# A change to a kernel

A Trainium2 kernel in raw Bass for eight cores. Each change is traced through the code before it is run; then its result is given, and at the end why.

## The inputs

From the reference program:

~~~python
D_MODEL = 1024
BATCH = 4
SEQ = 8192
DEPTH = 1
N_MEM = 256
HEAD_DIM = 64
N_ATTN_HEADS = 8
N_MEM_HEADS = 4
POOL_WINDOWS = (2, 4, 8, 16)
N_POOL_GROUPS = 4
POOL_GROUP_DIM = 64
D_ATTN = N_ATTN_HEADS * HEAD_DIM
D_POOL = N_POOL_GROUPS * POOL_GROUP_DIM
D_XMEM = N_MEM_HEADS * HEAD_DIM
D_MIX = D_ATTN + D_POOL + D_XMEM
D_IN = 3 * D_ATTN + D_POOL + D_XMEM
DILATED = ((128, 1), (512, 4), (2048, 16))
BLK = 128
D_FF = 4 * D_MODEL
EPS = 1e-6
kernel_name = 'hymba_dilated_pool_memory_layer'
def setup_inputs(seed: int = 0) -> dict:
    key = jax.random.key(seed)
    ks = jax.random.split(key, 13)
    def nrm(k, shape, fan_in):
        return jax.random.normal(k, shape, jnp.float32) * (fan_in ** -0.5)
    def gain(k, shape):
        return 1.0 + 0.1 * jax.random.normal(k, shape, jnp.float32)
    return {
        'x': jax.random.normal(ks[0], (BATCH, SEQ, D_MODEL), jnp.float32),
        'mem': jax.random.normal(ks[1], (BATCH, N_MEM, D_MODEL), jnp.float32),
        'g_mix': gain(ks[2], (DEPTH, D_MODEL)),
        'w_in': nrm(ks[3], (DEPTH, D_MODEL, D_IN), D_MODEL),
        'g_mem': gain(ks[4], (DEPTH, D_MODEL)),
        'w_mem_kv': nrm(ks[5], (DEPTH, D_MODEL, 2 * D_XMEM), D_MODEL),
        'w_pool': nrm(ks[6], (DEPTH, N_POOL_GROUPS, POOL_GROUP_DIM, POOL_GROUP_DIM), POOL_GROUP_DIM),
        'pool_scale': gain(ks[7], (DEPTH, D_POOL)),
        'w_out': nrm(ks[8], (DEPTH, D_MIX, D_MODEL), D_MIX),
        'g_ffn': gain(ks[9], (DEPTH, D_MODEL)),
        'w_ff1': nrm(ks[10], (DEPTH, D_MODEL, D_FF), D_MODEL),
        'w_ff2': nrm(ks[11], (DEPTH, D_FF, D_MODEL), D_FF),
        'g_final': gain(ks[12], (D_MODEL,)),
    }
~~~

## The kernel

This version passes the check below. Parts that the changes do not touch are left out, as marked.

~~~python
import itertools
import numpy as np
from contextlib import ExitStack
import concourse.bass as bass
import concourse.mybir as mybir
from concourse.bass_utils import run_bass_kernel_spmd
F32 = mybir.dt.float32
BF16 = mybir.dt.bfloat16
AF = mybir.ActivationFunctionType
ALU = mybir.AluOpType
D = 1024
SEQ = 8192
NB = 4
TOK = 512
NHALO = 4
NOWN = 8
EPS = 1e-6
NRING = 4
KSLOTS = 5
NTMP = 3
NHB = 4
NX1 = 7
P_KVM = 0
P_WIN = 1
P_WOUT = 5
P_FF1 = 7
P_FF2 = 15
NPIECES = 23
FFN_ORDER = [("ff1", 0), ("ff2", 0), ("ff1", 1), ("ff2", 1), ("ff1", 2), ("ff2", 2), ("ff1", 3), ("ff2", 3)]
SLOPES = [2.0 ** -(h + 1) for h in range(8)]
NT = NHALO + NOWN
NPB = 6
NSTAT = 8
HSLOT = {0: 0, 1: 1, 3: 2, 2: 3}
def proj_order(j):
    if j < NHALO - 1:
        return [1, 2]
    if j == NHALO - 1:
        return [1, 2, 3]
    return [0, 1, 3, 2] if j == NHALO else [0, 1, 2, 3]
def pe_transposed(which, j):
    if which == "M":
        return True
    if which == "A":
        return j < NHALO + 3
    return not NHALO + 2 <= j < NT - 1
def attention_batches():
    pairs = []
    for a in range(4):
        pairs += [((2 * a, p), (2 * a + 1, p)) for p in range(7)]
    for a in range(2):
        pairs += [((8 + 2 * a, k), (9 + 2 * a, k)) for k in range(2)]
    return pairs
def score_fronts(j):
    pairs = attention_batches()
    fronts = []
    for a in range(4):
        p = pairs[7 * a:7 * a + 7]
        fronts += [p[0:1], p[1:3], p[3:5], p[5:7]]
    return fronts + [pairs[28:30], pairs[30:32]]
FRONTS = {j: score_fronts(j) for j in range(NHALO, NHALO + NOWN)}
def last_part(hd, part):
    return part == (6 if hd < 8 else 1)
def pool_steps(j):
    out = []
    for ch in range(2):
        out.append(("s1", ch))
        out.append(("s2", ch))
        if ch == 1:
            out += [("s4", ch), ("s8", ch)]
        if j == NHALO:
            out += [("fixlo", ch), ("fixhi", ch)]
        out += [("dlo", ch), ("dhi", ch)]
    out.append(("margin", 0))
    return out
def work_order():
    w = []
    halo_issued = [4]
    def halo_row():
        n = halo_issued[0]
        if n < 4 * NHALO + 10:
            w.append(("row", n))
            halo_issued[0] += 1
    ring_next = [4]
    def ring():
        n = ring_next[0]
        if n < len(RING_SEQ):
            w.append(("ring", n))
            ring_next[0] += 1
    def a_hb(j, c):
        w.append(("hb", "A", j, c))
        if j <= NHALO + 1:
            halo_row()
        elif c < 2:
            w.append(("xa", j, c + 2))
    def m_hb(c):
        w.append(("hb", "M", 0, c))
        halo_row()
    def a_sq(j, c):
        w.append(("sq", "A", j, c))
    def a_tr(j, c):
        w.append(("tr", "A", j, c))
    def stage_c(j):
        w.extend(("vd1", j, b) for b in ([3] if j == NHALO - 1 else range(4)))
    def halo_hooks(j):
        n = j + 1
        if j == NHALO - 1:
            return {0: lambda: w.extend([("sq", "M", 0, 0), ("sq", "M", 0, 1)]), 1: lambda: m_hb(0),
                    2: lambda: (w.append(("tr", "M", 0, 0)), m_hb(1), a_sq(n, 0)),
                    3: lambda: (w.append(("tr", "M", 0, 1)), a_hb(n, 0), a_sq(n, 1)),
                    4: lambda: (a_tr(n, 0), a_hb(n, 1)), 5: lambda: a_sq(n, 2),
                    6: lambda: (a_tr(n, 1), a_hb(n, 2)), 7: lambda: a_sq(n, 3),
                    8: lambda: (a_tr(n, 2), a_hb(n, 3))}
        return {0: lambda: a_sq(n, 0), 1: lambda: (a_hb(n, 0), a_sq(n, 1)), 2: lambda: a_tr(n, 0),
                3: lambda: (a_hb(n, 1), a_sq(n, 2)), 4: lambda: a_tr(n, 1),
                5: lambda: (a_hb(n, 2), a_sq(n, 3)), 6: lambda: a_tr(n, 2), 7: lambda: a_hb(n, 3)}
    def own_hooks(j):
        p = j - 1
        return {1: lambda: w.extend([("hb", "J", p, 3), ("tr", "J", p, 0)]), 4: lambda: w.append(("tr", "J", p, 1)),
                6: lambda: w.append(("tr", "J", p, 2)), 8: lambda: w.append(("tr", "J", p, 3))}
    def projections(j, hooks):
        gi = 0
        for pi in proj_order(j):
            for ol in range(2 if pi == 3 and j < NHALO else 4):
                if gi in hooks:
                    hooks[gi]()
                gi += 1
                w.append(("proj", j, pi, ol))
            if j > NHALO:
                ring()
            if j >= NHALO and pi == 2:
                stage_c(j)
    def out_projection(j):
        for tc in range(4):
            for ch in range(2):
                w.append(("wout", j, tc, ch))
            if tc == 0 and NHALO < j < NT - 1:
                final_rows(j - 1, 3)
            w.append(("sq", "J", j, tc))
            if tc >= 1:
                w.append(("hb", "J", j, tc - 1))
        ring()
        ring()
    def final_rows(j, tc):
        w.append(("out", j, tc))
        if j + 1 < NT - 1 and tc == 0:
            w.append(("x1", j + 1, 3))
    def keep(j, k):
        if j == NHALO and cast_entry(FFN_ENTRY + k):
            w.append(("keepff", FFN_ENTRY + k))
# ... lines 151 to 160 left out
        tc, ch = (n % 4, n // 4) if q == 3 else (n // 2, n % 2)
# ... lines 162 to 180 left out
    def flush():
        while posts:
            w.append(posts.pop(0))
    def attention_items(j):
        items, waiting, backs, n_exps = [], [], 0, 0
        for n in range(len(FRONTS[j]) + 1):
            item = []
            if n < len(FRONTS[j]):
                item.append(("scores", j, n))
                waiting += FRONTS[j][n]
            items.append((1.2, item))
            for i, pair in enumerate([None] + (FRONTS[j][n - 1] if n >= 1 else [])):
                if pair is not None:
                    item = [("pv", j, *key) for key in pair]
                    extra = 1.5 if pair[0][1] == 0 and n > 1 else 0.0
                    items.append(((0.6 if i == 1 else 1.2) + extra, item))
                    backs += 1
                while waiting and n_exps < backs + NPB // 2:
                    item.append(("exps", j, waiting.pop(0)))
                    n_exps += 1
                if pair is not None and last_part(*pair[0]):
                    item.append(("norm", j, pair[0][0] // 2))
        return items
    def attention(item):
        for step in item:
            if step[0] == "pv" and step[3] == 0:
                flush()
            w.append(step)
            if step[0] == "norm":
                posts.append(("post", *step[1:]))
    def proj(j, pi, ol):
        w.append(("proj", j, pi, ol))
        if j == NHALO + 1 and ol == 3:
            ring()
    def first_projections():
        j = NHALO
        n = j + 1
        hooks = {0: lambda: a_sq(n, 0), 1: lambda: (a_hb(n, 0), a_sq(n, 1)), 2: lambda: a_tr(n, 0),
                 3: lambda: (a_hb(n, 1), a_sq(n, 2)), 4: lambda: a_tr(n, 1),
                 5: lambda: (a_hb(n, 2), a_sq(n, 3)), 6: lambda: a_tr(n, 2), 7: lambda: a_hb(n, 3)}
        for gi, (pi, ol) in enumerate([(2, 0), (2, 1), (2, 2), (2, 3), (3, 0), (3, 1), (0, 0), (1, 0)]):
            hooks[gi]()
            proj(j, pi, ol)
            if (pi, ol) == (2, 3):
                stage_c(j)
        a_tr(n, 3)
    def first_slot():
        j = NHALO
        items = attention_items(j)
        share = list(itertools.accumulate(weight for weight, _ in items))
        fronts = [k for k, (_, item) in enumerate(items) if item and item[0][0] == "scores"]
        at = [share[k] / share[-1] for k in fronts] + [1.0]
        dense = [[("proj", j, 0, 1), ("proj", j, 1, 1), ("memkv", 0), ("memkv", 1), ("memkv", 2), ("memkv", 3)],
                 [("proj", j, 0, 2), ("proj", j, 1, 2), ("proj", j + 1, 0, 0), ("proj", j + 1, 1, 0), ("proj", j, 3, 2)],
                 [("proj", j, 0, 3), ("proj", j, 1, 3), ("proj", j + 1, 0, 1), ("proj", j + 1, 1, 1), ("proj", j, 3, 3)],
                 [("proj", j + 1, 0, 2), ("proj", j + 1, 1, 2), ("proj", j + 1, 3, 0), ("proj", j + 1, 3, 1)],
                 [("proj", j + 1, 0, 3), ("proj", j + 1, 1, 3)]]
        fills = []
        for a, steps in enumerate(dense):
            lo, hi = at[4 * a], at[4 * a + 4] if a < 4 else 1.0
            fills += [(lo + (hi - lo) * i / len(steps), step) for i, step in enumerate(steps)]
        pool = [("pool", j, k) for k in range(len(pool_steps(j)))]
        for k, (_, item) in enumerate(items):
            while fills and share[k] >= fills[0][0] * share[-1]:
                flush()
                step = fills.pop(0)[1]
                if step[0] == "proj":
                    proj(*step[1:])
                else:
                    w.append(step)
                if step == ("memkv", 3):
                    w.extend(("x1", j, tc) for tc in range(4))
                    w.append(("gains",))
            attention(item)
            if pool and k > fronts[1] + 8:
                w.append(pool.pop(0))
        assert not fills and not pool
        w.extend([("xa", j + 2, 0), ("xa", j + 2, 1)])
        w.append(("banks", "wide", 2))
        proj(j + 1, 3, 2)
        flush()
        proj(j + 1, 3, 3)
        w.extend(("fold", i, ch) for i in range(2) for ch in range(2))
        w.extend(("foldkeep", i) for i in range(2))
        out_projection(j)
        for r in range(4):
            if r == 1:
                w.extend([("hb", "J", j, 3), ("tr", "J", j, 0)])
            elif r > 1:
                w.append(("tr", "J", j, r - 1))
            proj(j + 1, 2, r)
        stage_c(j + 1)
        w.append(("tr", "J", j, 3))
    def mixed_slot(j):
        last = j == NT - 1
        items = attention_items(j)
        n_items = len(items)
        share = list(itertools.accumulate(weight for weight, _ in items))
        n_mix = 50 if last else 58
        pool = [("pool", j, k) for k in range(len(pool_steps(j)))]
        ai = 0
        for g in range(64):
            if last and g == 56:
                w.append(("banks", "wide", 2))
                out_projection(j)
                w.append(("banks", "narrow", 1))
            if g % 16 < 8:
                flush()
            feed_forward(j - 1, g)
            flush()
            if last and 57 <= g < 61:
                if g == 57:
                    w.append(("hb", "J", j, 3))
                w.append(("tr", "J", j, g - 57))
            if g == 30:
                w.extend(("x1", j, tc) for tc in range(4 if last else 3))
            while ai < n_items and share[ai] * n_mix <= (g + 1) * share[-1] + 1e-6:
                attention(items[ai][1])
                ai += 1
                if pool and ai % 2 == 0:
                    w.append(pool.pop(0))
            if not last:
                c = g // 14
                if c < 4:
                    if g % 14 == 2:
                        a_sq(j + 1, c)
                    if g % 14 == 4:
                        a_hb(j + 1, c)
                    if g % 14 == 7:
                        a_tr(j + 1, c)
                        if c == 3 and j + 2 < NT:
                            w.extend([("xa", j + 2, 0), ("xa", j + 2, 1)])
            if g == 46:
                w.extend(pool)
                pool = []
        flush()
# ... lines 317 to 347 left out
def ring_sequence():
    ffn = []
    for q in range(4):
        ffn += [P_FF1 + 2 * q, P_FF1 + 2 * q + 1, P_FF2 + 2 * q, P_FF2 + 2 * q + 1]
    seq = []
    for j in range(NHALO, NT):
        if j != NHALO + 1:
            seq += [P_WIN + i for i in proj_order(j)]
        if j == NT - 1:
            seq += ffn[:-2] + [P_WOUT, P_WOUT + 1] + ffn[-2:]
        else:
            seq += (ffn if j > NHALO else []) + [P_WOUT, P_WOUT + 1]
    return seq + ffn
RING_SEQ = ring_sequence()
FFN_ENTRY = RING_SEQ.index(P_FF1)
N_EARLY = 6
def cast_entry(n):
    return FFN_ENTRY + N_EARLY <= n < FFN_ENTRY + 16
def pieces_of(step):
    kind = step[0]
    if kind == "proj":
        return [P_WIN + step[2]]
    if kind == "wout":
        return [P_WOUT + step[3]]
    if kind == "ff1":
        return [P_FF1 + 2 * step[2] + step[3] // 4]
    if kind == "ff2":
        return [P_FF2 + 6 + step[4]] if step[2] == 3 else [P_FF2 + 2 * step[2], P_FF2 + 2 * step[2] + 1]
    return []
class Once:
    def __init__(self, engine):
        self.engine = engine
        self.seen = {}
    def wait_ge(self, sem, value):
        if value > self.seen.get(id(sem), 0):
            self.engine.wait_ge(sem, value)
            self.seen[id(sem)] = value
def build_nc():
    nc = bass.Bass("TRN2", target_bir_lowering=False, dynamic_dma_scratch_size=4096)
    def din(name, shape, dtype=F32):
        return nc.dram_tensor(name, shape, dtype, kind="ExternalInput").ap()
# ... lines 389 to 402 left out
    outd = nc.dram_tensor("out", [NOWN * TOK, D], F32, kind="ExternalOutput").ap()
    sc = nc.dram_tensor("wscratch", [NPIECES, 128, 4096], BF16).ap()
    with ExitStack() as es:
        def sb(name, shape, dtype):
            return es.enter_context(nc.sbuf_tensor(name, shape, dtype))
        def psum(name, shape, dtype):
            return es.enter_context(nc.psum_tensor(name, shape, dtype))
        def sem(name):
            return es.enter_context(nc.semaphore(name))
        ring = [sb(f"ring{i}", [128, 4096], BF16) for i in range(NRING)]
        KT = sb("KT", [128, 4, KSLOTS * TOK], BF16)
        Vd1 = sb("Vd1", [128, 5, 4 * 192], BF16)
        Vd4 = sb("Vd4", [128, KSLOTS, 4, 4 * 192], BF16)
        aT = sb("aT", [128, 8, TOK], BF16)
        QA = sb("QA", [128, 4, TOK], BF16)
        qmA = sb("qmA", [128, 2, TOK], BF16)
        U = sb("U", [128, 2, 16 + TOK], F32)
# ... lines 420 to 426 left out
        x1 = [sb(f"x1_{i}", [128, D], F32) for i in range(NX1)]
        hbs = [sb(f"hb{i}", [128, D], BF16) for i in range(NHB)]
        hT = sb("hT", [128, 8, TOK], BF16)
# ... lines 430 to 436 left out
        wpool_s = sb("wpool_s", [128, 2, 128], BF16)
        csm_t = sb("csm_t", [128, 8], F32)
# ... lines 439 to 445 left out
        s_consts, s_kvm = sem("consts_in"), sem("kvm_in")
        s_whalo = {pi: sem(f"whalo_in{pi}") for pi in range(4)}
        s_conv = [sem(f"piece_converted{i}") for i in range(NPIECES)]
        s_ring = [sem(f"ring_in{i}") for i in range(NRING)]
        s_cast = [sem(f"ring_cast_in{i}") for i in range(NRING)]
        s_fold = [sem(f"fold_kept{i}") for i in range(2)]
        s_vd1 = [sem(f"vd1_in{i}") for i in range(5)]
        s_tr = [sem(f"hb_transposed{i}") for i in range(NHB)]
        s_xa = [sem(f"xa_in{i}") for i in range(2)]
# ... lines 455 to 459 left out
        mm_done, sc_done, pv_done, tp_done = sem("mm_done"), sem("sc_done"), sem("pv_done"), sem("tp_done")
        stat_done, exp_done, rc_done = sem("stat_done"), sem("exp_done"), sem("rc_done")
        relu_done, v_done, wpool_done, fold_done = sem("relu_done"), sem("v_done"), sem("wpool_done"), sem("fold_done")
# ... lines 463 to 472 left out
        def tick(s, by=1):
            total[id(s)] = total.get(id(s), 0) + by
            return total[id(s)]
        mm_at, freed_at, bank_of = {}, {}, {}
# ... lines 477 to 482 left out
        piece_slot = {}
        x1_at, ones_at, v_at, fin_at, proj_at = {}, {}, {}, {}, {}
        pool_at, vd1_at, q3_at = {}, {}, {}
        MMB = mm + scp
# ... lines 487 to 489 left out
        def next_bank(step, event):
            b = MMB[n_of["mm"] % wide]
            n_of["mm"] += 1
            bank_of[step] = b
            freed_at[step] = free_bank.get(id(b))
            free_bank[id(b)] = event
        def next_tmp(key, event):
            i = n_of["tmp"] % NTMP
            n_of["tmp"] += 1
            tmp_of[key] = tmp[i]
            tmp_free[key] = free_tmp.get(i)
            free_tmp[i] = event
        def new_row(key, buf, s):
            row_of[key] = buf
            row_at[key] = (s, tick(s, 16))
            row_free[key] = free_row.get(id(buf))
        def x1_buffer(j, tc):
            if j == NT - 1 and tc == 3:
                return xa[0], s_xap[0], s_outx
            i = (4 * j + tc) % NX1
            return x1[i], (s_x1 if j <= NHALO + 2 else s_x1p)[i], s_out[i]
# ... lines 511 to 514 left out
        for n, piece in enumerate(RING_SEQ):
# ... lines 516 to 519 left out
        for step in order:
# ... lines 521 to 647 left out
            if kind in ("proj", "wout", "ff1", "ff2"):
# ... lines 649 to 653 left out
                    n = ring_now[piece]
                    piece_slot[step, piece] = (n % NRING, ring_at[n])
                    ring_last[n] = mm_at[step]
                done = {"proj": step[-1] == 3, "wout": a[1] == 3 if kind == "wout" else False,
                        "ff1": step[-1] % 4 == 3,
                        "ff2": kind == "ff2" and (a[2] == 3 if a[1] == 3 else (a[2], a[3]) == (3, 1))}[kind]
                if done and not (kind == "proj" and a[0] <= NHALO):
                    for piece in pieces_of(step):
                        del ring_now[piece]
        last_proj = {j: max(mm_at[s] for s in mm_at if s[0] == "proj" and s[1] == j) for j in range(NT)}
# ... lines 664 to 668 left out
        def h_buffer(j):
            return h2T if j % 2 == 1 or j > NHALO else hT
        def t_dest(which, j, c):
            if which == "M":
                return aT[:, :, c * 128:(c + 1) * 128]
            return (h_buffer(j) if which == "A" else hT)[:, :, c * 128:(c + 1) * 128]
        def norm_source(which, j, c):
            if which == "A":
                row = ("row", 4 * j + c + (2 if j >= NHALO else 0)) if j <= NHALO + 1 else ("xa", j, c)
                return row_of[row], row_at[row]
            if which == "M":
                return row_of["row", 4 * NHALO + c], row_at["row", 4 * NHALO + c]
            if which == "J":
                return x1_buffer(j, c)[0], (x1_done, x1_at["wout", j, c, 1])
            return x1_buffer(j, c)[0], (x1_done, x1_at["ff2", j, 3, c, 1])
        def by_residue(ap):
            return ap.rearrange("p (c r) -> p r c", r=4)
        def v_view(ap, chunks):
            return ap.rearrange("p (c s d) -> p c s d", c=chunks, s=3)
        def mask_of(hd, part):
            if part < 5:
                return E16[:, hd, (0, 1, 2, 2, 3)[part], :].unsqueeze(1).to_broadcast([128, 4, 128])
            return E1[:, hd, :, :].unsqueeze(1).to_broadcast([128, 2, 2, 128])
        def tensor_engine():
            pe = Once(nc.tensor)
            def group(step, out_ap, pairs):
                if freed_at[step] is not None:
                    pe.wait_ge(*freed_at[step])
                for i, (l, r) in enumerate(pairs):
                    ins = nc.tensor.matmul(out_ap, lhsT=l, rhs=r, start=(i == 0), stop=(i == len(pairs) - 1))
                ins.then_inc(mm_done, 1)
            def score_matmuls(j, hd, part):
                p0 = 64 * (hd % 2)
# ... lines 702 to 705 left out
                Q = QA[p0:p0 + 64, pr, :]
                if part < 5:
                    slot = (j - part) % KSLOTS
                    K = KT[p0:p0 + 64, pr, slot * TOK:(slot + 1) * TOK].rearrange("p (a s) -> p a s", s=4)
# ... lines 710 to 719 left out
            for step in order:
# ... lines 721 to 778 left out
                elif kind == "pv":
# ... lines 780 to 783 left out
                    P = P_of[a]
# ... lines 785 to 813 left out
                    ins.then_inc(pv_done, 1)
                elif kind == "fold":
                    i, ch = a
                    slot, landed = piece_slot[("wout", NHALO, 0, i), P_WOUT + i]
                    pe.wait_ge(*landed)
                    pe.wait_ge(wpool_done, 2)
                    w = ring[slot][:].rearrange("p (k c) -> p k c", k=8)
                    group(step, bank_of[step][:], [(wpool_s[:, ch, :], w[:, 4 + ch, :])])
                elif kind == "wout":
                    j, tc, ch = a
                    slot, landed = piece_slot[step, P_WOUT + ch]
                    pe.wait_ge(*landed)
                    pe.wait_ge(y_done, y_at[j, 11])
                    pe.wait_ge(pool_done, pool_at[j, len(pool_steps(j)) - 2])
                    pe.wait_ge(fold_done, 4)
                    w = ring[slot][:].rearrange("p (k c) -> p k c", k=8)
                    group(step, bank_of[step][:], [(yT[:, k, tc * 128:(tc + 1) * 128], w[:, k, :]) for k in range(8)])
                elif kind == "ff1":
                    j, q, fl = a
                    slot, landed = piece_slot[step, P_FF1 + 2 * q + fl // 4]
                    pe.wait_ge(*landed)
                    for tc in range(4):
                        pe.wait_ge(*tr_at["J", j, tc])
# ... lines 837 to 839 left out
                elif kind == "ff2":
# ... lines 841 to 843 left out
                    for fl in range(8):
# ... lines 845 to 847 left out
                        else:
                            slot, landed = piece_slot[step, P_FF2 + 2 * q + fl // 4]
                            w = ring[slot][:].rearrange("p (f c) -> p f c", f=4)[:, fl % 4, ch * 512:(ch + 1) * 512]
                        pe.wait_ge(*landed)
                        pe.wait_ge(square_done, q3_at["ff1", j, q, fl])
                        ins = nc.tensor.matmul(bank_of[step][:], lhsT=aT[:, fl, tc * 128:(tc + 1) * 128], rhs=w,
                                               start=(fl == 0), stop=(fl == 7))
                    ins.then_inc(mm_done, 1)
        def scalar_engine():
            act = Once(nc.scalar)
            act.wait_ge(s_gmix, 48)
            for step in order:
# ... lines 860 to 875 left out
                elif kind == "proj" and a[1] == 2:
                    j, _, r = a
                    if step in ones_at:
                        act.wait_ge(ones_done, ones_at[step])
                    act.wait_ge(mm_done, mm_at[step])
                    nc.scalar.copy(out=v_view(Vd4[:, j % KSLOTS, r, :], 4)[:, :, 0::2, :],
                                   in_=bank_of[step][:].rearrange("p (c s d) -> p c s d", c=4, s=2)).then_inc(v_done, 1)
                elif kind == "exps":
                    j, pair = a
                    for key in pair:
                        k = (j, *key)
                        act.wait_ge(sc_done, sc_at[k])
                        if P_free[k] is not None:
                            act.wait_ge(pv_done, pv_at[P_free[k]])
                        bias = -32.0 * 16.0 * SLOPES[key[0]] if key[0] < 8 and key[1] == 3 else 0.0
                        nc.scalar.activation(out=P_of[k][:], in_=bank_of[k][:].rearrange("p (a b) -> p a b", a=4),
                                             func=AF.Exp, bias=bias).then_inc(exp_done, 1)
                elif kind == "norm":
                    j, pr = a
                    rc = tmp_of[step]
                    if tmp_free[step] is not None:
                        act.wait_ge(*tmp_free[step])
                    for hd in (2 * pr, 2 * pr + 1):
                        lo, up = 64 * (hd % 2), 64 - 64 * (hd % 2)
                        act.wait_ge(pv_done, pv_at[j, hd, 6 if hd < 8 else 1])
                        nc.scalar.activation(out=rc[lo:lo + 64, :], in_=bank_of["ob", j, hd][up:up + 64, :],
                                             func=AF.Ln).then_inc(rc_done, 1)
                    act.wait_ge(rc_done, rc_at[j, pr] - 1)
                    nc.scalar.activation(out=rc[:], in_=rc[:], func=AF.Exp, scale=-1.0).then_inc(rc_done, 1)
                elif kind == "fold":
                    i, ch = a
                    slot = piece_slot[("wout", NHALO, 0, i), P_WOUT + i][0]
                    if i == 0 and ch == 0:
                        act.wait_ge(s_consts, 48)
                        for c in range(2):
                            nc.scalar.activation(out=wpool_s[:, c, :], in_=aT[:, c, 256:512].bitcast(F32), func=AF.Copy,
                                                 scale=csm_t[:, 1 + c:2 + c]).then_inc(wpool_done, 1)
                    act.wait_ge(mm_done, mm_at[step])
                    nc.scalar.copy(out=ring[slot][:].rearrange("p (k c) -> p k c", k=8)[:, 4 + ch, :],
                                   in_=bank_of[step][:]).then_inc(fold_done, 1)
                elif kind == "ff1":
                    act.wait_ge(mm_done, mm_at[step])
                    if tmp_free[step] is not None:
                        act.wait_ge(*tmp_free[step])
                    nc.scalar.activation(out=tmp_of[step][:], in_=bank_of[step][:], func=AF.Relu).then_inc(relu_done, 1)
        def vector_engine():
            dve = Once(nc.vector)
            W = 16 + TOK
# ... lines 924 to 944 left out
            nc.vector.memset(vmA[:], 1.0).then_inc(init_done, 1)
            dve.wait_ge(init_done, 2)
            dve.wait_ge(s_gmix, 48)
            for step in order:
                kind, a = step[0], step[1:]
                if kind == "hb":
# ... lines 951 to 953 left out
                    if a[0] == "M":
                        dve.wait_ge(s_gmem, 16)
                    if a[0] == "J":
                        dve.wait_ge(s_gains, 32)
                    dve.wait_ge(stat_done, stat_at[a])
                    if hb_free[a] is not None:
                        dve.wait_ge(*hb_free[a])
                    nc.vector.scalar_tensor_tensor(out=hbs[hb_no[a] % NHB][:], in0=src[:], scalar=stat[:, 2, i:i + 1],
                                                   in1=gain[:], op0=ALU.mult, op1=ALU.mult).then_inc(hb_done, 1)
                elif kind == "tr" and pe_transposed(a[0], a[1]):
                    dve.wait_ge(tp_done, tp_at[a])
                    nc.vector.tensor_copy(out=t_dest(*a), in_=bank_of[step][:].bitcast(BF16).rearrange("p (k t) -> p k t", k=8)).then_inc(tpc_done, 1)
                elif kind == "proj":
                    j, pi, ol = a
                    if pi == 2:
                        if step in ones_at:
# ... lines 970 to 973 left out
                            else:
                                dve.wait_ge(pv_done, pv_at[j - 1, 7, 6] if j > NHALO else 0)
                                nc.vector.memset(ones, 1.0).then_inc(ones_done, 1)
                        continue
                    dve.wait_ge(mm_done, mm_at[step])
                    src = bank_of[step][:]
                    if pi == 0:
# ... lines 981 to 985 left out
                    elif ol < 2:
                        dve.wait_ge(pool_done, pool_at[step])
                        ins = nc.vector.tensor_copy(out=U[:, ol, 16:16 + TOK], in_=src)
                    else:
# ... lines 990 to 1005 left out
                elif kind == "exps":
                    j, pair = a
                    dve.wait_ge(s_consts, 48)
                    for key in pair:
# ... lines 1010 to 1012 left out
                        P = P_of[k][:] if key[1] < 5 else P_of[k][:].rearrange("p (a b) q -> p a b q", a=2)
                        dve.wait_ge(exp_done, exp_at[k])
                        nc.vector.tensor_tensor(out=P, in0=P, in1=mask_of(*key), op=ALU.mult).then_inc(mask_done, 1)
                elif kind == "post":
# ... lines 1017 to 1019 left out
                    for hd in (2 * pr, 2 * pr + 1):
                        lo = 64 * (hd % 2)
                        nc.vector.tensor_tensor(out=yT[lo:lo + 64, chunk, :], in0=bank_of["ob", j, hd][lo:lo + 64, :],
                                                in1=tmp_of["norm", j, pr][lo:lo + 64, :], op=ALU.mult).then_inc(y_done, 1)
                elif kind == "pool":
                    j, i = a
                    dve.wait_ge(proj_done, u_last[j])
                    dve.wait_ge(pool_done, pool_at[a] - 1)
                    if j > NHALO:
                        dve.wait_ge(mm_done, mm_at["wout", j - 1, 3, 1])
                    pool_op(j, *pool_steps(j)[i]).then_inc(pool_done, 1)
                elif kind in ("wout", "ff2"):
                    j, tc, ch = a[0], a[-2], a[-1]
                    rows = x1_buffer(j, tc)[0][:, ch * 512:(ch + 1) * 512]
                    if kind == "wout":
                        dve.wait_ge(*row_at["x1", j, tc])
                    else:
                        before = ("ff2", j, a[1] - 1, tc, ch) if a[1] else ("wout", j, tc, ch)
                        dve.wait_ge(x1_done, x1_at[before])
                    dve.wait_ge(mm_done, mm_at[step])
                    nc.vector.tensor_tensor(out=rows, in0=rows, in1=bank_of[step][:], op=ALU.add).then_inc(x1_done, 1)
                elif kind == "ff1":
                    rt = tmp_of[step]
                    dve.wait_ge(relu_done, q3_at[step])
                    nc.vector.tensor_tensor(out=aT[:, a[2], :], in0=rt[:], in1=rt[:], op=ALU.mult).then_inc(square_done, 1)
                elif kind == "out":
                    j, tc = a
                    i = stat_no["L", j, tc] % NSTAT
                    buf = x1_buffer(j, tc)[0]
                    dve.wait_ge(stat_done, stat_at["L", j, tc])
                    nc.vector.scalar_tensor_tensor(out=buf[:], in0=buf[:], scalar=stat[:, 2, i:i + 1], in1=gb_fin[:],
                                                   op0=ALU.mult, op1=ALU.mult).then_inc(fin_done, 1)
        def load_rows(e, queue, step):
            kind, j, c = step
            if (j <= NHALO + 2) != (queue == "sp"):
                return
            eng = nc.sync if queue == "sp" else nc.gpsimd
            if row_free[step] is not None:
                e.wait_ge(*row_free[step])
            src = xh[j * TOK:(j + 1) * TOK, :]
            src = src[c * 128:(c + 1) * 128, :] if kind == "xa" else src.rearrange("(c r) d -> r c d", r=4)[c]
            eng.dma_start(out=row_of[step][:], in_=src).then_inc(row_at[step][0], 16)
        def sync_engine():
            sp = Once(nc.sync)
            def halo_row(n):
                if row_free["row", n] is not None:
                    sp.wait_ge(*row_free["row", n])
                nc.sync.dma_start(out=row_of["row", n][:], in_=halo_rows[n]).then_inc(row_at["row", n][0], 16)
            halo_row(0)
            nc.sync.dma_start(out=gb_mix[:], in_=gbs[0]).then_inc(s_gmix, 16)
            halo_row(1)
            nc.sync.dma_start(out=csm_t[:], in_=csm[:, :]).then_inc(s_gmix, 16)
            nc.sync.dma_start(out=cpc_t[:], in_=cpc[:, :, :]).then_inc(s_gmix, 16)
            halo_row(2)
            halo_row(3)
            sp.wait_ge(s_whalo[1], 16)
            for step in order:
                kind, a = step[0], step[1:]
# ... lines 1078 to 1081 left out
                elif kind == "gmem":
                    nc.sync.dma_start(out=x1[0][:], in_=gbs[3]).then_inc(s_gmem, 16)
                elif kind == "gains":
                    nc.sync.dma_start(out=gb_ffn[:], in_=gbs[1]).then_inc(s_gains, 16)
                    nc.sync.dma_start(out=gb_fin[:], in_=gbs[2]).then_inc(s_gains, 16)
                elif kind == "keep":
                    sp.wait_ge(s_whalo[a[0]], 16)
                    nc.sync.dma_start(out=sc[P_WIN + a[0]], in_=ring[HSLOT[a[0]]][:]).then_inc(s_conv[P_WIN + a[0]], 16)
                elif kind == "foldkeep":
                    i = a[0]
                    slot = piece_slot[("wout", NHALO, 0, i), P_WOUT + i][0]
                    sp.wait_ge(fold_done, 2 * i + 2)
                    nc.sync.dma_start(out=sc[P_WOUT + i][:, 2048:3072], in_=ring[slot][:, 2048:3072]).then_inc(s_fold[i], 16)
                elif kind == "keepff":
                    n = a[0]
                    sp.wait_ge(*ring_at[n])
                    nc.sync.dma_start(out=sc[RING_SEQ[n]], in_=ring[n % NRING][:]).then_inc(s_conv[RING_SEQ[n]], 16)
                elif kind == "ring" and not cast_entry(a[0]):
                    n = a[0]
                    slot, piece = n % NRING, RING_SEQ[n]
                    for i in range(2):
                        if n >= NRING and RING_SEQ[n - NRING] == P_WOUT + i or piece == P_WOUT + i and n > RING_SEQ.index(piece):
                            sp.wait_ge(s_fold[i], 16)
                    sp.wait_ge(s_conv[piece], 16)
                    if NRING <= n < 2 * NRING:
                        sp.wait_ge(s_conv[RING_SEQ[n - NRING]], 16)
                    if n >= NRING:
                        sp.wait_ge(mm_done, ring_last[n - NRING])
                        if cast_entry(n - NRING):
                            sp.wait_ge(s_conv[RING_SEQ[n - NRING]], 16)
                    nc.sync.dma_start(out=ring[slot][:], in_=sc[piece]).then_inc(s_ring[slot], 16)
                elif kind == "vd1":
                    j, b = a
                    g = (4 * j + b) % 5
                    sp.wait_ge(v_done, v_last[j])
                    nc.sync.dma_start(out=Vd1[:, g, :], in_=Vd4[32 * b:32 * b + 32, j % KSLOTS, :, :]).then_inc(s_vd1[g], 16)
                elif kind == "tr" and not pe_transposed(a[0], a[1]):
                    which, j, c = a
                    sp.wait_ge(hb_done, hb_at[a])
                    sp.wait_ge(mm_done, last_proj[j - 1] if which == "A" else last_ff1[j - 1])
                    i = hb_no[a] % NHB
                    nc.sync.dma_start_transpose(out=t_dest(*a), in_=hbs[i][:]).then_inc(s_tr[i], 16)
            for i in range(NX1):
                sp.wait_ge(s_out[i], total[id(s_out[i])])
            sp.wait_ge(s_outx, total[id(s_outx)])
        def pool_engine():
            pool = Once(nc.gpsimd)
            def converted(idx, src, dst):
                nc.gpsimd.dma_start(out=dst, in_=src).then_inc(s_conv[idx], 16)
            def columns(idx, w, c0):
                converted(idx, w[:, c0:c0 + 512].rearrange("(k p) c -> p k c", p=128),
                          sc[idx].rearrange("p (k c) -> p k c", k=8))
            def straight(dst, w, c0, s):
                nc.gpsimd.dma_start(out=dst.rearrange("p (k c) -> p k c", k=8),
                                    in_=w[:, c0:c0 + 512].rearrange("(k p) c -> p k c", p=128)).then_inc(s, 16)
# ... lines 1137 to 1145 left out
            def ffn_source(piece):
                if piece < P_FF2:
                    c0 = 512 * (piece - P_FF1)
                    return w_ff1[:, c0:c0 + 512].rearrange("(k p) c -> p k c", p=128)
                i = piece - P_FF2
                if i >= 6:
                    c0 = 512 * (i - 6)
                    return w_ff2[3072:4096, c0:c0 + 512].rearrange("(f p) c -> p f c", p=128)
                return w_ff2[512 * i:512 * i + 512, :].rearrange("(f p) c -> p f c", p=128)
            def parts(piece):
                return 4 if P_FF2 <= piece < P_FF2 + 6 else 8
# ... lines 1157 to 1215 left out
    wpool = np.zeros((128, 2, 128), np.float32)
    for ch in range(2):
# ... lines 1218 to 1236 left out
        for ch in range(2):
# ... lines 1238 to 1248 left out
_NC_CACHE = {}
def kernel(x, mem, g_mix, w_in, g_mem, w_mem_kv, w_pool, pool_scale, w_out, g_ffn, w_ff1, w_ff2, g_final):
    in_maps = _prepare_inputs(x, mem, g_mix, w_in, g_mem, w_mem_kv, w_pool, pool_scale, w_out, g_ffn, w_ff1, w_ff2,
                              g_final)
    if "nc" not in _NC_CACHE:
        _NC_CACHE["nc"] = build_nc()
    nc = _NC_CACHE["nc"]
    res = run_bass_kernel_spmd(nc, in_maps, core_ids=list(range(8)))
    out = np.zeros((NB, SEQ, D), np.float32)
    for core in range(8):
        b, half = core // 2, core % 2
        out[b, half * (SEQ // 2):(half + 1) * (SEQ // 2)] = res.results[core]["out"]
    return out
~~~

## The check

Each version is built for the chip and then run in the instruction-level simulator with its race detector on. The run must end, and the outputs must be finite and agree with the reference within bounds. A version can fail by a data race, a semaphore race, a deadlock, NaN or inf, wrong values, a read of memory that it has not written, or a refusal by the build. The simulator fills memory that was never written with NaN and refuses most reads of bytes that still belong to an earlier tile.

## Change 1, to the kernel above

~~~diff
--- before.py
+++ after.py
@@ -31,13 +31,13 @@
 NT = NHALO + NOWN
 NPB = 6
 NSTAT = 8
-HSLOT = {0: 0, 1: 1, 3: 2, 2: 3}
+HSLOT = {0: 0, 1: 1, 2: 2, 3: 3}
 def proj_order(j):
     if j < NHALO - 1:
         return [1, 2]
     if j == NHALO - 1:
         return [1, 2, 3]
-    return [0, 1, 3, 2] if j == NHALO else [0, 1, 2, 3]
+    return [0, 1, 2, 3]
 def pe_transposed(which, j):
     if which == "M":
         return True
@@ -139,8 +139,9 @@
             w.append(("sq", "J", j, tc))
             if tc >= 1:
                 w.append(("hb", "J", j, tc - 1))
-        ring()
-        ring()
+        if j > NHALO:
+            ring()
+            ring()
     def final_rows(j, tc):
         w.append(("out", j, tc))
         if j + 1 < NT - 1 and tc == 0:
@@ -210,7 +211,7 @@
                 posts.append(("post", *step[1:]))
     def proj(j, pi, ol):
         w.append(("proj", j, pi, ol))
-        if j == NHALO + 1 and ol == 3:
+        if j == NHALO + 1 and ol == (1 if pi == 3 else 3):
             ring()
     def first_projections():
         j = NHALO
@@ -226,50 +227,62 @@
         a_tr(n, 3)
     def first_slot():
         j = NHALO
+        n = j + 1
         items = attention_items(j)
-        share = list(itertools.accumulate(weight for weight, _ in items))
-        fronts = [k for k, (_, item) in enumerate(items) if item and item[0][0] == "scores"]
-        at = [share[k] / share[-1] for k in fronts] + [1.0]
-        dense = [[("proj", j, 0, 1), ("proj", j, 1, 1), ("memkv", 0), ("memkv", 1), ("memkv", 2), ("memkv", 3)],
-                 [("proj", j, 0, 2), ("proj", j, 1, 2), ("proj", j + 1, 0, 0), ("proj", j + 1, 1, 0), ("proj", j, 3, 2)],
-                 [("proj", j, 0, 3), ("proj", j, 1, 3), ("proj", j + 1, 0, 1), ("proj", j + 1, 1, 1), ("proj", j, 3, 3)],
-                 [("proj", j + 1, 0, 2), ("proj", j + 1, 1, 2), ("proj", j + 1, 3, 0), ("proj", j + 1, 3, 1)],
-                 [("proj", j + 1, 0, 3), ("proj", j + 1, 1, 3)]]
-        fills = []
-        for a, steps in enumerate(dense):
-            lo, hi = at[4 * a], at[4 * a + 4] if a < 4 else 1.0
-            fills += [(lo + (hi - lo) * i / len(steps), step) for i, step in enumerate(steps)]
+        dense = {0: [("memkv", 0), ("memkv", 1), ("memkv", 2), ("memkv", 3), ("proj", j, 0, 1), ("proj", j, 1, 1)],
+                 1: [("proj", j, 3, 2), ("proj", n, 0, 0), ("proj", n, 1, 0)],
+                 2: [("proj", j, 3, 3), ("proj", n, 0, 1), ("proj", n, 1, 1)],
+                 3: [("proj", n, 3, 0)]}
+        seams = {1: [("proj", j, 0, 2), ("proj", j, 1, 2)], 2: [("proj", j, 0, 3), ("proj", j, 1, 3)],
+                 3: [("proj", n, 0, 2), ("proj", n, 1, 2)], 4: [("proj", n, 0, 3), ("proj", n, 1, 3)],
+                 5: [("proj", n, 3, 2), ("proj", n, 3, 3)]}
         pool = [("pool", j, k) for k in range(len(pool_steps(j)))]
-        for k, (_, item) in enumerate(items):
-            while fills and share[k] >= fills[0][0] * share[-1]:
-                flush()
-                step = fills.pop(0)[1]
-                if step[0] == "proj":
-                    proj(*step[1:])
-                else:
-                    w.append(step)
-                if step == ("memkv", 3):
-                    w.extend(("x1", j, tc) for tc in range(4))
-                    w.append(("gains",))
+        def fill(step):
+            flush()
+            if step[0] == "proj":
+                proj(*step[1:])
+            else:
+                w.append(step)
+            if step == ("memkv", 3):
+                w.append(("wpool",))
+                w.append(("wload", 1))
+                w.extend(("x1", j, tc) for tc in range(4))
+                w.append(("gains",))
+            if step == ("proj", j, 1, 3):
+                w.append(("wload", 0))
+        pair, since, within = 0, 0, list(dense[0])
+        for _, item in items:
+            seam = [key[2] // 2 for key in item if key[0] == "pv" and key[3] == 0 and key[2] % 2 == 0 and key[2] > 0]
+            if seam:
+                while within:
+                    fill(within.pop(0))
+                pair, since, within = seam[0], 0, list(dense.get(seam[0], []))
+                for step in seams[pair]:
+                    fill(step)
+                if pair == 4:
+                    w.extend(("fold", i, ch) for i in range(2) for ch in range(2))
+                    w.extend(("foldkeep", i) for i in range(2))
+            elif within and since % 2 == 1:
+                fill(within.pop(0))
+            since += 1
             attention(item)
-            if pool and k > fronts[1] + 8:
+            if pool and pair > 0 or pool and not within:
                 w.append(pool.pop(0))
-        assert not fills and not pool
+        assert not within and not pool
         w.extend([("xa", j + 2, 0), ("xa", j + 2, 1)])
         w.append(("banks", "wide", 2))
-        proj(j + 1, 3, 2)
+        proj(n, 2, 0)
         flush()
-        proj(j + 1, 3, 3)
-        w.extend(("fold", i, ch) for i in range(2) for ch in range(2))
-        w.extend(("foldkeep", i) for i in range(2))
+        proj(n, 2, 1)
         out_projection(j)
-        for r in range(4):
-            if r == 1:
-                w.extend([("hb", "J", j, 3), ("tr", "J", j, 0)])
-            elif r > 1:
-                w.append(("tr", "J", j, r - 1))
-            proj(j + 1, 2, r)
-        stage_c(j + 1)
+        w.append(("hb", "J", j, 3))
+        w.append(("tr", "J", j, 0))
+        proj(n, 2, 2)
+        w.append(("tr", "J", j, 1))
+        proj(n, 2, 3)
+        stage_c(n)
+        w.append(("tr", "J", j, 2))
+        proj(n, 3, 1)
         w.append(("tr", "J", j, 3))
     def mixed_slot(j):
         last = j == NT - 1
@@ -356,11 +369,11 @@
         if j == NT - 1:
             seq += ffn[:-2] + [P_WOUT, P_WOUT + 1] + ffn[-2:]
         else:
-            seq += (ffn if j > NHALO else []) + [P_WOUT, P_WOUT + 1]
+            seq += ffn + [P_WOUT, P_WOUT + 1] if j > NHALO else []
     return seq + ffn
 RING_SEQ = ring_sequence()
 FFN_ENTRY = RING_SEQ.index(P_FF1)
-N_EARLY = 6
+N_EARLY = 10
 def cast_entry(n):
     return FFN_ENTRY + N_EARLY <= n < FFN_ENTRY + 16
 def pieces_of(step):
@@ -368,7 +381,7 @@
     if kind == "proj":
         return [P_WIN + step[2]]
     if kind == "wout":
-        return [P_WOUT + step[3]]
+        return [P_WOUT + step[3]] if step[1] > NHALO else []
     if kind == "ff1":
         return [P_FF1 + 2 * step[2] + step[3] // 4]
     if kind == "ff2":
@@ -448,6 +461,7 @@
         s_conv = [sem(f"piece_converted{i}") for i in range(NPIECES)]
         s_ring = [sem(f"ring_in{i}") for i in range(NRING)]
         s_cast = [sem(f"ring_cast_in{i}") for i in range(NRING)]
+        s_wout = [sem(f"first_wout_in{i}") for i in range(2)]
         s_fold = [sem(f"fold_kept{i}") for i in range(2)]
         s_vd1 = [sem(f"vd1_in{i}") for i in range(5)]
         s_tr = [sem(f"hb_transposed{i}") for i in range(NHB)]
@@ -654,7 +668,7 @@
                     n = ring_now[piece]
                     piece_slot[step, piece] = (n % NRING, ring_at[n])
                     ring_last[n] = mm_at[step]
-                done = {"proj": step[-1] == 3, "wout": a[1] == 3 if kind == "wout" else False,
+                done = {"proj": step[-1] == (1 if step[1:3] == (NHALO + 1, 3) else 3), "wout": a[1] == 3 if kind == "wout" else False,
                         "ff1": step[-1] % 4 == 3,
                         "ff2": kind == "ff2" and (a[2] == 3 if a[1] == 3 else (a[2], a[3]) == (3, 1))}[kind]
                 if done and not (kind == "proj" and a[0] <= NHALO):
@@ -681,6 +695,8 @@
             if which == "J":
                 return x1_buffer(j, c)[0], (x1_done, x1_at["wout", j, c, 1])
             return x1_buffer(j, c)[0], (x1_done, x1_at["ff2", j, 3, c, 1])
+        def first_wout(i):
+            return (hT, aT)[i][:].rearrange("p a t -> p (a t)")
         def by_residue(ap):
             return ap.rearrange("p (c r) -> p r c", r=4)
         def v_view(ap, chunks):
@@ -814,19 +830,19 @@
                     ins.then_inc(pv_done, 1)
                 elif kind == "fold":
                     i, ch = a
-                    slot, landed = piece_slot[("wout", NHALO, 0, i), P_WOUT + i]
-                    pe.wait_ge(*landed)
+                    pe.wait_ge(s_wout[i], 16)
                     pe.wait_ge(wpool_done, 2)
-                    w = ring[slot][:].rearrange("p (k c) -> p k c", k=8)
+                    w = first_wout(i).rearrange("p (k c) -> p k c", k=8)
                     group(step, bank_of[step][:], [(wpool_s[:, ch, :], w[:, 4 + ch, :])])
                 elif kind == "wout":
                     j, tc, ch = a
-                    slot, landed = piece_slot[step, P_WOUT + ch]
-                    pe.wait_ge(*landed)
+                    if j > NHALO:
+                        slot, landed = piece_slot[step, P_WOUT + ch]
+                        pe.wait_ge(*landed)
                     pe.wait_ge(y_done, y_at[j, 11])
                     pe.wait_ge(pool_done, pool_at[j, len(pool_steps(j)) - 2])
                     pe.wait_ge(fold_done, 4)
-                    w = ring[slot][:].rearrange("p (k c) -> p k c", k=8)
+                    w = (ring[slot][:] if j > NHALO else first_wout(ch)).rearrange("p (k c) -> p k c", k=8)
                     group(step, bank_of[step][:], [(yT[:, k, tc * 128:(tc + 1) * 128], w[:, k, :]) for k in range(8)])
                 elif kind == "ff1":
                     j, q, fl = a
@@ -902,16 +918,15 @@
                                              func=AF.Ln).then_inc(rc_done, 1)
                     act.wait_ge(rc_done, rc_at[j, pr] - 1)
                     nc.scalar.activation(out=rc[:], in_=rc[:], func=AF.Exp, scale=-1.0).then_inc(rc_done, 1)
+                elif kind == "wpool":
+                    act.wait_ge(s_consts, 48)
+                    for c in range(2):
+                        nc.scalar.activation(out=wpool_s[:, c, :], in_=aT[:, c, 256:512].bitcast(F32), func=AF.Copy,
+                                             scale=csm_t[:, 1 + c:2 + c]).then_inc(wpool_done, 1)
                 elif kind == "fold":
                     i, ch = a
-                    slot = piece_slot[("wout", NHALO, 0, i), P_WOUT + i][0]
-                    if i == 0 and ch == 0:
-                        act.wait_ge(s_consts, 48)
-                        for c in range(2):
-                            nc.scalar.activation(out=wpool_s[:, c, :], in_=aT[:, c, 256:512].bitcast(F32), func=AF.Copy,
-                                                 scale=csm_t[:, 1 + c:2 + c]).then_inc(wpool_done, 1)
                     act.wait_ge(mm_done, mm_at[step])
-                    nc.scalar.copy(out=ring[slot][:].rearrange("p (k c) -> p k c", k=8)[:, 4 + ch, :],
+                    nc.scalar.copy(out=first_wout(i).rearrange("p (k c) -> p k c", k=8)[:, 4 + ch, :],
                                    in_=bank_of[step][:]).then_inc(fold_done, 1)
                 elif kind == "ff1":
                     act.wait_ge(mm_done, mm_at[step])
@@ -962,6 +977,8 @@
                                                    in1=gain[:], op0=ALU.mult, op1=ALU.mult).then_inc(hb_done, 1)
                 elif kind == "tr" and pe_transposed(a[0], a[1]):
                     dve.wait_ge(tp_done, tp_at[a])
+                    if a[:2] == ("J", NHALO):
+                        dve.wait_ge(s_fold[0], 16)
                     nc.vector.tensor_copy(out=t_dest(*a), in_=bank_of[step][:].bitcast(BF16).rearrange("p (k t) -> p k t", k=8)).then_inc(tpc_done, 1)
                 elif kind == "proj":
                     j, pi, ol = a
@@ -1040,6 +1057,7 @@
                     nc.vector.tensor_tensor(out=rows, in0=rows, in1=bank_of[step][:], op=ALU.add).then_inc(x1_done, 1)
                 elif kind == "ff1":
                     rt = tmp_of[step]
+                    dve.wait_ge(s_fold[1], 16)
                     dve.wait_ge(relu_done, q3_at[step])
                     nc.vector.tensor_tensor(out=aT[:, a[2], :], in0=rt[:], in1=rt[:], op=ALU.mult).then_inc(square_done, 1)
                 elif kind == "out":
@@ -1087,11 +1105,17 @@
                 elif kind == "keep":
                     sp.wait_ge(s_whalo[a[0]], 16)
                     nc.sync.dma_start(out=sc[P_WIN + a[0]], in_=ring[HSLOT[a[0]]][:]).then_inc(s_conv[P_WIN + a[0]], 16)
+                elif kind == "wload":
+                    i = a[0]
+                    sp.wait_ge(s_conv[P_WOUT + i], 16)
+                    sp.wait_ge(mm_done, last_proj[NHALO] if i == 0 else mm_at["memkv", 3])
+                    if i == 1:
+                        sp.wait_ge(wpool_done, 2)
+                    nc.sync.dma_start(out=first_wout(i), in_=sc[P_WOUT + i]).then_inc(s_wout[i], 16)
                 elif kind == "foldkeep":
                     i = a[0]
-                    slot = piece_slot[("wout", NHALO, 0, i), P_WOUT + i][0]
                     sp.wait_ge(fold_done, 2 * i + 2)
-                    nc.sync.dma_start(out=sc[P_WOUT + i][:, 2048:3072], in_=ring[slot][:, 2048:3072]).then_inc(s_fold[i], 16)
+                    nc.sync.dma_start(out=sc[P_WOUT + i][:, 2048:3072], in_=first_wout(i)[:, 2048:3072]).then_inc(s_fold[i], 16)
                 elif kind == "keepff":
                     n = a[0]
                     sp.wait_ge(*ring_at[n])
@@ -1100,7 +1124,7 @@
                     n = a[0]
                     slot, piece = n % NRING, RING_SEQ[n]
                     for i in range(2):
-                        if n >= NRING and RING_SEQ[n - NRING] == P_WOUT + i or piece == P_WOUT + i and n > RING_SEQ.index(piece):
+                        if piece == P_WOUT + i:
                             sp.wait_ge(s_fold[i], 16)
                     sp.wait_ge(s_conv[piece], 16)
                     if NRING <= n < 2 * NRING:
~~~

### Trace

1. Hunks in order.
   - `HSLOT` and `proj_order` reorder ring slots 2 and 3.
   - `out_projection(4)` loses two `ring()` calls, and `proj` issues its ring step for piece 3 at `ol == 1`.
   - `first_slot` replaces thresholds by `dense`/`seams` with a `since` counter, and adds the steps `wpool` and `wload`.
   - `RING_SEQ` drops the first wout pair, `N_EARLY` goes from 6 to 10, and `pieces_of` and `done` follow.
   - New semaphores `s_wout[2]` appear. `first_wout(i)` places the first wout pieces in `hT` and `aT`, which fold, wout and foldkeep then use.
   - The weight scaling moves to its own ACT step.
   - DVE waits on `s_fold` before the J transposes of tile 4 and before the ff1 squares.
   - SP gains `wload`, and its ring wait on `s_fold` is narrowed.

2. Ring order. `RING_SEQ` now begins 1,2,3,4 (P_WIN+0..3) and then the 16 FFN pieces, so FFN_ENTRY = 4. `HSLOT` puts piece i in slot i, which agrees with n % 4. The calls come at proj(5,0,3) → n=4, slot 0; (5,1,3) → n=5, slot 1; (5,2,3) → n=6, slot 2; (5,3,1) → n=7, slot 3. Is (5,3,1) the last use of slot 3? (5,3,0), (5,3,2) and (5,3,3) precede it, and it is emitted after `proj(n, 2, 3)`. `done` tests `step[1:3] == (NHALO + 1, 3)` with `ol` 1, so `ring_now` is dropped at the same step. The two sequence entries removed equal the two `ring()` calls removed.

3. Cast entries were 12..21 and are now 14..19. FFN entries 4..13 therefore need pool-side conversions. The lines of `pool_engine` that make them are left out; nothing is concluded from them.

4. `hT` as a weight buffer. `hT` is 8×512 bf16, 4096 elements per partition, the size of one piece. Tile 4 projections read it, while tile 5 reads `h2T` by `h_buffer`. `wload 0` waits `last_proj[NHALO]`, which is proj(4,3,3), emitted later in `dense[2]`. Does SP block something PE needs before that projection? `wload 0` follows proj(4,1,3) in seam 2, and proj(4,3,3) is the first fill of `dense[2]`. No printed SP load lies between them, so this wait is satisfiable.
   The later overwrite is by J transposes of tile 4. DVE waits `tp_done` from a PE transpose issued after all eight wout matmuls. The Trainium skill says matmuls start and complete in program order on TensorE. `dve.wait_ge(s_fold[0], 16)` covers the foldkeep DMA's read.

5. `aT`. `wload 1` waits `mm_at["memkv", 3]` and `wpool_done` 2, so both the memory columns 0:256 and the staged weights in columns 256:512 have been consumed. ff1 squares wait `s_fold[1]`, and their relu input comes from a PE matmul behind the wout group. Foldkeep's `2048:3072` is k = 4 and 5, the blocks that fold rewrote. `fold_done` ≥ 2 for i=0 and ≥ 4 for i=1 come after both copies of each piece, since ACT runs them in order. Later WOUT ring reads wait `s_fold` as well as `s_conv`. ACT's copy operands keep their shapes, with bf16 output in SBUF.

6. The new schedule of `first_slot`. Do the Q and K chunks of each head pair come before the scores that use them? `first_projections` emits only (0,0) and (1,0) for tile 4, which is head pair 0. Fronts are 4 per head pair: front 0 = part 0, fronts 1 to 3 = parts 1-2, 3-4, 5-6. Front 4 is `pairs[7:8]` = ((2,0),(3,0)).
   `attention_items` puts score front n ahead of the pv items of front n−1. The items and their `since` values are S0:0, S1:1, pv0:2, S2:3, pv1:4, pv2:5, S3:6, pv3:7, pv4:8, S4:9, pv5:10, pv6:11, S5:12, then the pv of heads 2 and 3, part 0, at 13.

7. The fills run by hand. `elif within and since % 2 == 1` pops one step before the item:
   - since 1 (S1): memkv 0
   - since 3 (S2): memkv 1
   - since 5 (pv2): memkv 2
   - since 7 (pv3): memkv 3, wpool, wload 1, x1, gains
   - since 9 (S4): proj(4,0,1), then S4
   - since 11 (pv6): proj(4,1,1)

   The seam test needs a `pv` with part 0 and an even head > 0, so it first fires at item 13. Its `while within` drain finds the list already empty and cannot help S4, which is emitted four items earlier.

8. What does S4 read? `score_matmuls(4, 2, 0)` takes `slot = (j - part) % KSLOTS` with part 0, so slot 4, the tile's own slot, and `K = KT[p0:p0 + 64, pr, ...]`, with pr 1 for heads 2 and 3. The K piece is `pi` 1: pi 0 is skipped for the halo, pi 2 goes to `Vd4` and pi 3 to `U` and `qmA`. Chunk 1 of the tile's own K is thus what proj(4,1,1) makes, and PE issues that after S4 in `order`. PE walks `for step in order` in one queue.

9. Did the earlier schedule avoid this? It placed the `dense[0]` steps at thresholds below `at[4]`, the share of front 4 itself, and its `while` ran before `attention(item)`. (0,1) and (1,1) were both emitted ahead of S4. The new code anchors on the pv seam, two score fronts later.

10. What happens at S4? The exact wait in the score branch is left out. The printed design keys projections in `proj_at` with `proj_done`, filled over the whole order before the engines are emitted. A wait that guards K chunk 1 needs DVE's copy from proj(4,1,1), and DVE's copy waits `mm_done` of a matmul behind S4 in PE's own queue. PE would wait for its own later instruction. Only a missing or weaker wait would turn this into a read of K that has not been written, and per-chunk projections interleaved with attention in the earlier schedule required such a wait.

11. Other pairs. Pair 2's chunk (4,0,2),(4,1,2) is emitted in seam 1, at the pv item after S5, before S8. Pair 3's is in seam 2, before S12. These are in order. Tile 5 chunks all precede `mixed_slot(5)`. Proj(5,3,1) arrives last, before tile 5's pool steps.

12. Weighing. The buffer moves into `hT` and `aT` are closed by `last_proj`, memkv, `wpool_done` and `s_fold`. The score front for heads 2 and 3, part 0, stands ahead of the K projection that it needs in the same in-order PE queue. This occurs on every schedule, in tile 4's first attention. The forecast is a hang: PE stops at S4, and DVE, ACT and SP then wait behind it. A read of K that has not been written is the lesser alternative if the unseen wait is weaker.

Verdict before the run: it deadlocks (chance of passing: 6 in 100).

### Result

The version deadlocked.

~~~text
DeadlockException: Deadlock detected!
simulate(): machine quiescent with 5 timeline(s) still parked — deadlock:
  Core 0: ACT waits for PE, PE waits for DVE, DVE waits for ACT.
  Core 0: ACT is stuck at I-12660 (EventSemaphore, just before kernel.py:907): sc_done (Sem181) is 14 and must be >= 15. PE I-851 (Matmult, kernel.py:792) would add 1, but comes 9 instructions after I-842, where PE is stuck; 497 more instructions would add to it.
  Core 0: PE is stuck at I-842 (EventSemaphore, just before kernel.py:792): proj_done (Sem193) is 23 and must be >= 24. DVE I-16020 (TensorCopy, kernel.py:1002) would add 1, but comes 5 instructions after I-16015, where DVE is stuck; 90 more instructions would add to it.
  Core 0: DVE is stuck at I-16015 (EventSemaphore, just before kernel.py:1032): exp_done (Sem185) is 14 and must be >= 15. ACT I-12662 (Activation, kernel.py:907) would add 1, but comes 2 instructions after I-12660, where ACT is stuck; 497 more instructions would add to it.
  Core 0: PL is stuck at I-19668 (EventSemaphore, just before kernel.py:1192): mm_done (Sem180) is 47 and must be >= 114. PE I-874 (Matmult, kernel.py:714) would add 1, but comes 32 instructions after I-842, where PE is stuck; 698 more instructions would add to it.
  Core 0: SP is stuck at I-19165 (EventSemaphore, just before kernel.py:1114): mm_done (Sem180) is 47 and must be >= 56. PE I-874 (Matmult, kernel.py:714) would add 1, but comes 32 instructions after I-842, where PE is stuck; 698 more instructions would add to it.
~~~

## Trying a fix

Steps 7, 8 and 10 found this. The 14 in `sc_done` is S0 to S3, so PE stands at S4. Missing `proj_done` 24 is DVE's copy of proj(4,1,1), whose matmuls follow S4 on PE, while DVE already stands at an earlier mask multiply, awaiting S4's exponential. Both projections must precede S4.

~~~diff
--- before.py
+++ after.py
@@ -230,5 +230,5 @@
         n = j + 1
         items = attention_items(j)
-        dense = {0: [("memkv", 0), ("memkv", 1), ("memkv", 2), ("memkv", 3), ("proj", j, 0, 1), ("proj", j, 1, 1)],
+        dense = {0: [("proj", j, 0, 1), ("proj", j, 1, 1), ("memkv", 0), ("memkv", 1), ("memkv", 2), ("memkv", 3)],
                  1: [("proj", j, 3, 2), ("proj", n, 0, 0), ("proj", n, 1, 0)],
                  2: [("proj", j, 3, 3), ("proj", n, 0, 1), ("proj", n, 1, 1)],
~~~

The two projections now fall at `since` 1 and 3, ahead of S4 at 9. The memory steps end at 11, long before heads 8 and 9 need them, and `within` empties at the same item, so the pool steps keep their places. Chunks 2 and 3 already precede S8 and S12. `wload` 1 and the `x1` loads come slightly later. The risk is a second fault that the deadlock hid in the reused `hT` and `aT` or in left-out lines. Chance of passing: 77 in 100.

The patched version passed the check.

The run confirms that issuing the two projections first removes the deadlock, and that the reused buffers pass with it; the patched version was not run on a chip. The patch cures the fault: it restores the earlier order inside `dense[0]` and adds no wait. It gives up only the early place of the memory steps, so `wpool`, `wload` 1, the `x1` loads and the gains are issued after them, before item 11 instead of item 7.

## Why change 1 failed

The rule comes from the code and the message: a wait must not need an instruction later in its own engine's stream, whether directly or through another engine's queue. Before the change, the share thresholds protected these lines, since every step of `dense[0]` was emitted before S4.

A chip would hang too: the Trainium skill has matmuls in program order and ScalarE and VectorE queues as strict FIFO, and lists unsatisfiable semaphore waits as a hang cause (not run).

The trace in hindsight. The forecast was right, by the true cause. Steps 7 and 8 decided it, and both hold.

Step 10 rested on the left-out score wait, and the message settles it. The message also shows DVE parked earlier than step 10 described, at a mask wait that stands before the copy of proj(4,1,1).

Step 4's wait closes: SP needs `mm_done` 56, which counts out as proj(4,3,3), so SP is stuck only behind PE. Step 3's left-out conversions and the `hT`/`aT` reuse passed the check in the patched version.

To carry over. When attention and projection steps are re-interleaved in one shared order, number the items and check that each head pair's Q and K projections stand before its first score front, not merely before its first pv step.
